# A change to a kernel

A Trainium2 kernel in raw Bass. Each change is traced through the code before it is run; then its result is given, and at the end why.

## The inputs

From the reference program:

~~~python
D_MODEL = 1024
BATCH = 1
SEQ = 512
DEPTH = 2
DEC_BATCH = 8
DEC_SEQ = 4
PAST_LEN = 256
PAGE_SIZE = 128
HEAD_DIM = 64
N_HEADS_A = 6
N_KV_A = 2
N_HEADS_B = 6
N_IDX_HEADS = 4
IDX_DIM = 64
TOPK_MAX = 256
POOL_WINDOWS = (2, 4, 8, 16)
N_POOL_GROUPS = 4
POOL_GROUP_DIM = 64
POOL_STATE = 15
WIDTH_A = N_HEADS_A * HEAD_DIM
WIDTH_KV_A = N_KV_A * HEAD_DIM
WIDTH_B = N_HEADS_B * HEAD_DIM
WIDTH_C = N_POOL_GROUPS * POOL_GROUP_DIM
MIX_WIDTH = WIDTH_A + WIDTH_B + WIDTH_C
IN_SPLITS = (WIDTH_A, WIDTH_KV_A, WIDTH_KV_A, N_IDX_HEADS * IDX_DIM, IDX_DIM, N_IDX_HEADS, WIDTH_B, WIDTH_B, WIDTH_B, WIDTH_C)
IN_WIDTH = sum(IN_SPLITS)
D_FF = 2816
CONV_WIDTH = 3
PLE_DIM = 256
ROPE_THETA = 10000.0
Q_BLOCK = 128
EPS = 1e-6
kernel_name = 'hybrid_dsa_stickbreak_pool_decoder_step'
~~~

The reference program's inputs, by name, type and shape:

~~~text
x_prompt: float32 [1, 512, 1024]
x_sample: float32 [8, 4, 1024]
cache_a_k: float32 [2, 20, 128, 2, 64]
cache_a_v: float32 [2, 20, 128, 2, 64]
cache_idx_k: float32 [2, 20, 128, 64]
cache_b_k: float32 [2, 20, 128, 6, 64]
cache_b_v: float32 [2, 20, 128, 6, 64]
state_pool: float32 [2, 8, 15, 256]
state_conv: float32 [2, 8, 2, 2816]
page_table: int32 [8, 2]
p_prompt: float32 [2, 1, 512, 256]
p_sample: float32 [2, 8, 4, 256]
g_attn: float32 [2, 1024]
w_in: float32 [2, 1024, 2372]
g_q_a: float32 [2, 64]
g_k_a: float32 [2, 64]
w_pool: float32 [2, 4, 64, 64]
pool_scale: float32 [2, 256]
w_out: float32 [2, 1024, 1024]
g_ffn: float32 [2, 1024]
w_up: float32 [2, 1024, 5632]
conv_w: float32 [2, 3, 2816]
conv_b: float32 [2, 2816]
w_down: float32 [2, 2816, 1024]
g_ple: float32 [2, 1024]
w_ple_gate: float32 [2, 1024, 1024]
w_ple_proj: float32 [2, 256, 1024]
~~~

## The kernel

This version passes the check below. Parts that the changes do not touch are left out, as marked.

~~~python
from contextlib import ExitStack
import concourse.bass as bass
import numpy as np
from concourse import mybir
F32 = mybir.dt.float32
F32R = mybir.dt.float32r
BF16 = mybir.dt.bfloat16
I32 = mybir.dt.int32
ALU = mybir.AluOpType
ACT = mybir.ActivationFunctionType
AX = mybir.AxisListType
P = 128
D = 1024
KD = D // P
LAYERS = 2
TP = 512
NB = 8
NS = 4
TS = NB * NS
T = TP + TS
HALF = T // 2
PAST = 256
PAGE = 128
NPAGES = NB * PAST // PAGE
NPOOL = NPAGES * 5 // 4
HD = 64
DFF = 2816
KF = DFF // P
PLE = 256
EPS = 1e-6
TOKW = [P, P, P, P, TS]
TILES = len(TOKW)
# ... lines 33 to 35 left out
U_IN, U_F, U_OUT, U_UP, U_DOWN, U_PROJ, U_GATE = 0, 12, 20, 28, 72, 96, 98
UNITS = 106
RAW, SPLIT = 4, 2
# ... lines 39 to 52 left out
ND = 960
V_ATTN, V_FFN, V_PLE, V_CW, V_CB, V_PS = 0, 8, 16, 24, 90, 112
NV = 114
# ... lines 56 to 98 left out
def build(nc, t_in, t_out):
    ctx = ExitStack()
    with ctx:
        def sb(name, shape, dt=F32, where=None):
            return (where or ctx).enter_context(nc.sbuf_tensor(name, shape, dt))
# ... lines 104 to 108 left out
        con_bf = sb("con_bf", [P, 4, P], BF16)
# ... lines 110 to 121 left out
        V = sb("V", [P, TILES, 512], F32, att)
        dcon = sb("dcon", [P, ND], F32, att)
# ... lines 124 to 182 left out
        IK = sb("IK", [P, NPAGES, HD], F32, dec)
# ... lines 184 to 186 left out
        st_d = sb("st_d", [96, 2, 4], F32, dec)
        bb_n = sb("bb_n", [TS, TS], BF16, dec)
        wic = sb("wic", [P, 1], F32, dec)
# ... lines 190 to 198 stand in the diff
        acc = sb("acc", [P, T], F32, ple)
        ple.close()
        edge = ExitStack()
        xy = sb("xy", [P, 5, D], F32, edge)
        mask = sb("mask", [P, 2 * P], F32, edge)
        edge.close()
        whole.close()
# ... lines 206 to 217 stand in the diff
        Cr = sb("Cr", [P, 2, T], F32, ffn)
        bH = sb("bH", [P, KD, T], F32R, ffn)
        bL = sb("bL", [P, KD, T], F32R, ffn)
        ffn.close()
        ps = ctx.enter_context(nc.psum_tensor("ps", [P, 8, 512], F32))
        per_layer = {}
        def sg(name, per=1):
# ... lines 225 to 231 stand in the diff
        w_ld = [sg(f"w_ld{s}", 0) for s in range(RAW)]
        w_hi, w_lo, w_used = sg("w_hi", UNITS), sg("w_lo", UNITS), sg("w_used", UNITS)
        vec_ld, vec_tr, vec_ev = sg("vec_ld", 6 * 16), sg("vec_tr"), sg("vec_ev")
        lay_ld = sg("lay_ld", 6 * 16)
        h_new = sg("h_new", 24)
        n_zero, n_sq, n_add, n_ss, n_rec = sg("n_zero", 3), sg("n_sq", 24), sg("n_add", 21), sg("n_ss", 3), sg("n_rec", 3)
        a_hi, a_lo = sg("a_hi", 24), sg("a_lo", 24)
# ... lines 239 to 259 left out
        ik_mm, ik_ev, ik_sc = sg("ik_mm", 2), sg("ik_ev", 2), sg("ik_sc", 1)
        kt_mm, kt_ev, kq_mm = sg("kt_mm", NPAGES), sg("kt_ev", NPAGES), sg("kq_mm", NPAGES)
# ... lines 262 to 264 left out
        vp_use, d_hi, d_lo = sg("vp_use", NPAGES), sg("d_hi", 2), sg("d_lo", 2)
        st_ld, st_tr, st_ev, g_zero = sg("st_ld", 16), sg("st_tr", 1), sg("st_ev", 1), sg("g_zero", 1)
        g_ev, g_pre, c_1, c_2, c_3 = sg("g_ev", KF), sg("g_pre", KF), sg("c_1", KF), sg("c_2", KF), sg("c_3", KF)
        s_g, s_r, s_mul = sg("s_g", KF), sg("s_r", KF), sg("s_mul", KF)
        v_mul, f_hi, f_lo, g_keep = sg("v_mul", KF), sg("f_hi", KF), sg("f_lo", KF), sg("g_keep", KF)
        p_ld, pp_tr, pp_hi, pp_lo = sg("p_ld", 32), sg("pp_tr", 1), sg("pp_hi", 3), sg("pp_lo", 3)
# ... lines 271 to 274 left out
        ident = con[:, C_ID:C_ID + P]
        ntri, nones, mean = con[:, C_NTRI:C_NTRI + P], con[:, C_NONE:C_NONE + P], con[:, C_ONE:C_ONE + P]
        eps, one = con[:, C_EPS:C_EPS + 1], con[:, C_1:C_1 + 1]
        id_bf, bb_bf, ba_bf = con_bf[:, 0, :], con_bf[:, 1, :], con_bf[:, 2, :]
        def hold(eng):
# ... lines 280 to 286 stand in the diff
        F_BANK = [1, 3, 5, 6, 6, 6, 6, 6]
        def act_at(of, f):
            return of[:, bass.ds(f, 1), :].rearrange("p o n -> p (o n)")
        def halves(ap2):
            return ap2.rearrange("p (h n) -> p h n", h=2)
        def psh(b):
            return ps[:, b:b + 2, 0:HALF]
# ... lines 294 to 297 left out
        def normed(i):
            return (aH, aL) if i % 3 == 0 else (bH, bL)
# ... lines 300 to 330 left out
        qim = a_tmp[:, :, :].rearrange("p a n -> p (a n)")[:, 0:NB * P].rearrange("p (b n) -> p b n", n=P)
        def k_page(pg):
            if pg == 0:
                return dcon[:, 0:512]
# ... lines 335 to 341 left out
                return VP[:, pg, :]
            return V[:, pg - 4, :] if pg < 8 else k_page(pg - 8)
        block = ctx.enter_context(nc.Block())
# ... lines 345 to 354 stand in the diff
                for name, row, n in (("g_attn", V_ATTN, KD), ("g_ffn", V_FFN, KD), ("g_ple", V_PLE, KD),
                                     ("conv_b", V_CB, KF), ("pool_scale", V_PS, 2)):
                    sp.dma_start(raw[row:row + n, :], t_in[name][L, :].rearrange("o (k p) -> (o k) p", p=P)).then_inc(vec_ld, 16)
                sp.dma_start(raw[V_CW:V_CW + 3 * KF, :], t_in["conv_w"][L, :, :].rearrange("o j (k p) -> (o j k) p", p=P)).then_inc(vec_ld, 16)
            for l in range(LAYERS):
                L = bass.ds(l, 1)
                def at(s, n):
                    return l * per_layer[s.name] + n
                def load_unit(u, i=0, per_turn=0):
                    sp.wait_ge(w_lo, at(w_lo, u + i * per_turn + 1))
                    hold(sp)
                    L = bass.ds(l + u // UNITS, 1)
                    slot = raw_slot(l, u)
                    raw = w_raw[slot]
                    u = u % UNITS
                    k8 = raw[:, :].rearrange("p (k n) -> p k n", k=8)
                    if u < U_F:
                        a, b = CHUNK[u // 4]
                        src = [(raw[:, :].rearrange("p (k n) -> p k n", k=2)[:, :, 0:b - a],
                                t_in["w_in"][L, 2 * P * (u % 4):2 * P * (u % 4 + 1), a:b].rearrange("o (k p) n -> p (o k) n", p=P))]
                    elif u < U_OUT:
                        c = F_COL[u - U_F]
                        src = [(k8, t_in["w_in"][L, :, c:c + P].rearrange("o (k p) n -> p (o k) n", p=P))]
                    elif u < U_UP:
                        m = u - U_OUT
                        w = t_in["w_out"][L, :, m * P:m * P + P]
                        src = [(k8[HD * n:HD * n + HD, 0:3, :],
                                w[:, 3 * HD * n:3 * HD * (n + 1), :].rearrange("o (j p) n -> p (o j) n", p=HD)) for n in range(2)]
                        src.append((k8[:, 3:8, :], w[:, 3 * P:, :].rearrange("o (k p) n -> p (o k) n", p=P)))
                    elif u < U_DOWN:
                        f2, val = (u - U_UP) // 2, (u - U_UP) % 2
                        cols = bass.ds(i * (P * per_turn // 2) + (f2 * P + val * DFF), P)
                        src = [(k8, t_in["w_up"][L, :, cols].rearrange("o (k p) n -> p (o k) n", p=P))]
                    elif u < U_PROJ:
# ... lines 389 to 391 left out
                        src = [(k8[:, 0:nk, :], t_in["w_down"][L, D * part_:D * part_ + nk * P, cols].rearrange("o (k p) n -> p (o k) n", p=P))]
                    elif u < U_GATE:
                        q = u - U_PROJ
                        src = [(raw[:, :].rearrange("p (k n) -> p k n", k=2),
                                t_in["w_ple_proj"][L, :, 512 * q:512 * q + 512].rearrange("o (k p) n -> p (o k) n", p=P))]
                    else:
                        cols = slice(P * (u - U_GATE), P * (u - U_GATE) + P)
                        src = [(k8, t_in["w_ple_gate"][L, :, cols].rearrange("o (k p) n -> p (o k) n", p=P))]
# ... lines 400 to 402 left out
                if l == 0:
                    for u in range(RAW):
                        load_unit(u)
                    sp.wait_ge(page_ld, 16)
                sp.wait_ge(h_new, at(h_new, KD))
                sp.dma_start(dcon[:], t_in["dcon"][:, 0:ND]).then_inc(lay_ld, 16)
                sp.dma_start(gains[:, 0, :], t_in["g_q_a"][L, :].rearrange("o d -> (o d)").partition_broadcast(P)).then_inc(lay_ld, 16)
                sp.dma_start(gains[:, 1, :], t_in["g_k_a"][L, :].rearrange("o d -> (o d)").partition_broadcast(P)).then_inc(lay_ld, 16)
                for m in range(2):
                    sp.dma_start(w_pool[:, m, :], t_in["w_pool"][L, 2 * m:2 * m + 2].rearrange("o h c d -> (o h c) d")).then_inc(lay_ld, 16)
                sp.dma_start(pst_tok[0:NB * 15, :], t_in["state_pool"][L].rearrange("o b r c -> (o b r) c")).then_inc(lay_ld, 16)
# ... lines 414 to 429 left out
                for pg in range(NPAGES):
                    r = page_number(pg)
                    sp.dma_start(IK[:, pg, :], t_in["cache_idx_k"][L, bass.ds(r, 1)].rearrange("o a p d -> (o a p) d")).then_inc(ik_ld, 16)
# ... lines 433 to 452 left out
                for pg in range(13, NPAGES):
# ... lines 454 to 463 left out
                    load_values(pg)
                for pg in range(8, NPAGES):
# ... lines 466 to 474 stand in the diff
                    load_unit(u)
# ... lines 476 to 488 stand in the diff
                sp.wait_ge(kv_out, at(kv_out, 10 * 16))
                hold(sp)
            for t in range(TILES):
                sp.wait_ge(y_ev, 2 * t + 2)
                if t < 4:
                    sp.dma_start(t_out["y_prompt"][0, P * t:P * t + P, :], xy[:, t, :]).then_inc(y_out, 16)
                else:
                    sp.dma_start(t_out["y_sample"].rearrange("b s d -> (b s) d"), xy[0:TS, 4, :]).then_inc(y_out, 16)
            sp.wait_ge(y_out, 16 * TILES)
        @block.gpsimd
        def _(pool):
            for l in range(LAYERS):
                L = bass.ds(l, 1)
                steps = Steps(l, POOL_STEPS)
                def at(s, n):
                    return l * per_layer[s.name] + n
                def store(name, t, inner, src, landed):
# ... lines 506 to 509 left out
                    pool.dma_start(to, src[0:TOKW[t]]).then_inc(landed, 16)
# ... lines 511 to 522 left out
                if l == 0:
                    pool.wait_ge(h_new, KD)
# ... lines 525 to 566 left out
                def pool_means(m):
# ... lines 568 to 575 left out
                    up, us = u_p[:, m, :], u_s[:, m, :, :]
                    def view(x):
                        return x[:, 0:UN], x[:, UN:].rearrange("p (b r) -> p b r", r=19)
                    src = (up, us)
                    for s in range(2 * m + 2):
# ... lines 581 to 588 left out
                        low, src = src, dst
                    for rows, s2 in ((slice(0, HD), low), (slice(HD, P), src)):
                        inv = con[rows, C_INVW + m:C_INVW + m + 1]
                        late, new = pooled[rows, m, 16:TP], pooled[rows, m, TP:].rearrange("p (b s) -> p b s", s=NS)
# ... lines 593 to 600 left out
                        ins = pool.tensor_tensor(pooled[rows, m, 0:16], first16[rows, :], up[rows, 15:31], ALU.subtract)
# ... lines 602 to 667 left out
        def _(act):
            for l in range(LAYERS):
                steps = Steps(l, ACT_STEPS)
                def at(s, n):
                    return l * per_layer[s.name] + n
                def copy(out, in_, scale=1.0):
                    return act.activation(out, in_, ACT.Copy, scale=scale)
                def split(u, i=0, per_turn=0):
# ... lines 676 to 680 left out
                    for a, b in cols:
                        ins = copy(w_H[u % SPLIT][:, a:b], w_raw[slot][:, a:b])
# ... lines 683 to 693 left out
                def root(i):
# ... lines 695 to 698 left out
                    for out, mean_sq, e in rows:
                        ins = act.activation(out, mean_sq, ACT.Ln, bias=e)
                    ins.then_inc(act_step, steps.step())
                    act.wait_ge(act_step, steps.value())
                    for out, mean_sq, e in rows:
                        ins = act.activation(out, out, ACT.Exp, scale=-0.5)
                    ins.then_inc(n_rec, 1)
                if l == 0:
                    act.wait_ge(vec_tr, 1)
                    for q in range(LAYERS):
                        ins = copy(vecT[q][:, :], ps[:, 2 + q, 0:NV])
# ... lines 710 to 729 left out
                def leave(c, t):
# ... lines 731 to 735 left out
                    src, r = ps[0:n, (5 * c + t) % 7, :], r_col[0:n, t:t + 1]
                    if c == 0:
                        if t == 0:
                            act.wait_ge(n_rec, at(n_rec, 1))
                        ins = copy(x_tok[0:n, t, :], src, r)
                    elif c == 1:
                        copy(V[0:n, t, 0:128], src[:, 0:128], r)
                        act.wait_ge(rope_ok, at(rope_ok, t + 1))
                        ins = copy(x_tok[0:n, t, 0:324], src[:, 128:452], r)
                    else:
                        ins = copy(V[0:n, t, 128:512], src[:, 0:384], r)
# ... lines 747 to 757 left out
                for m in range(2):
                    ins = copy(u_s[:, m, :, 0:15], ps[:, 7, 128 * m:128 * m + 120].rearrange("p (b r) -> p b r", r=15))
# ... lines 760 to 831 left out
                copy(aH[:, 5, 0:TP], ps[:, 5, :]).then_inc(b_hi, 1)
                keys_back(3)
                keys_back(4)
                def a_exp(u):
                    t, s = u // 3, u % 2
                    W = P * (t + 1)
# ... lines 838 to 844 left out
                def a_turned(u):
                    t, j = u // 3, u % 3
                    for n in range(2):
# ... lines 848 to 851 left out
                        copy(probT[:, 0:t + 1, n, j, :], ps[:, TURN_BANK[m % 3], 0:P * (t + 1)].rearrange("p (b q) -> p b q", q=P)).then_inc(pt_ev, 1)
                def a_hi_out(t):
                    act.wait_ge(o_mm, at(o_mm, t + 1))
                    copy(aH[:, 0:3, P * t:P * t + P], ps[:, 4, 0:384].rearrange("p (j q) -> p j q", q=P)).then_inc(o_hi, 1)
# ... lines 856 to 862 left out
                for q in range(2):
                    act.wait_ge(ik_mm, at(ik_mm, q + 1))
                    copy(KTi[:, 4 * q:4 * q + 4, :], ps[:, q, :].rearrange("p (b n) -> p b n", n=P)).then_inc(ik_ev, 1)
# ... lines 866 to 870 left out
                for pg in range(NPAGES):
                    act.wait_ge(kt_mm, at(kt_mm, pg + 1))
                    if pg >= 2:
                        act.wait_ge(kq_mm, at(kq_mm, pg - 1))
                    copy(KT[:, pg % 2, :], ps[:, 5 - pg % 2, :]).then_inc(kt_ev, 1)
                    if pg == 1:
                        act.wait_ge(ik_sc, at(ik_sc, 1))
# ... lines 878 to 891 left out
                act.activation(A_n[:, :], ps[0:TS, 0, 0:192], ACT.Exp).then_inc(d_A, 1)
                act.wait_ge(d_ptm, at(d_ptm, 1))
                for n in range(2):
# ... lines 895 to 908 stand in the diff
                    act.wait_ge(g_pre, at(g_pre, f + 1))
                    act.wait_ge(g_ev, at(g_ev, f + 1))
# ... lines 911 to 913 left out
                    act.wait_ge(g_keep, at(g_keep, f + 1))
                    act.activation(G[:, slot, 2:GW], Cv[:, slot, :], ACT.Sigmoid).then_inc(s_g, 1)
                    split(U_UP + uo + 3, i, per_turn)
                    act.wait_ge(v_mul, at(v_mul, f + 3))
                    copy(act_at(actH, f), a_tmp[:, slot, :]).then_inc(f_hi, 1)
                act.wait_ge(g_zero, at(g_zero, 1))
# ... lines 920 to 939 stand in the diff
                        if mm < 3:
                            act.wait_ge(pr_mm, at(pr_mm, 3 * q + mm + 1))
                        else:
                            act.wait_ge(w_used, at(w_used, U_PROJ + q + SPLIT + 1))
                        copy(halves(projT[:, m, :]), psh(PROJ_BANK[m % 3])).then_inc(pr_ev, 1)
                    split(U_PROJ + q + 2)
                    if q == 0:
                        root(2)
                for m in range(KD):
                    if m + 2 < KD or l + 1 < LAYERS:
# ... lines 950 to 952 left out
                    if m >= 1 and l + 1 < LAYERS:
                        norm_block(3, m - 1)
                if l + 1 < LAYERS:
                    norm_block(3, KD - 1)
                assert steps.n == ACT_STEPS, steps.n
        @block.vector
# ... lines 959 to 971 stand in the diff
                    dve.wait_ge(emb_tr, i + 1)
# ... lines 973 to 978 stand in the diff
                    return l * per_layer[s.name] + n
                def split(u, i=0, per_turn=0):
                    dve.wait_ge(w_hi, at(w_hi, u + i * per_turn + 1))
                    for a, b in unit_cols(u):
                        ins = dve.tensor_tensor(w_L[u % SPLIT][:, a:b], w_raw[raw_slot(l, u)][:, a:b],
                                                w_H[u % SPLIT][:, a:b].bitcast(F32), ALU.subtract)
                    ins.then_inc(w_lo, 1)
                def lo(out, full, hi):
                    return dve.tensor_tensor(out, full, hi.bitcast(F32), ALU.subtract)
# ... lines 988 to 1011 left out
                def rotate(t, heads, parts):
# ... lines 1013 to 1025 left out
                    for out, a0, a1, order in parts:
# ... lines 1027 to 1030 left out
                        ins = dve.tensor_tensor(out, i0, i1, ALU.add)
                    ins.then_inc(rope_ok, 1)
# ... lines 1033 to 1042 left out
                def weigh(t, e0, e1):
                    W = P * (t + 1)
                    sc = score_of(t)
                    for e in range(e0, e1):
                        n = 4 * (t - 1) + e
                        dve.wait_ge(i_relu, at(i_relu, n + 1))
                        if e == 0:
                            ins = dve.tensor_scalar(sc, relu_s[:, n % 2, 0:W], wi[:, t, 0:1], None, ALU.mult)
                        else:
                            dve.wait_ge(i_sc, at(i_sc, n))
                            ins = dve.scalar_tensor_tensor(sc, relu_s[:, n % 2, 0:W], wi[:, t, e:e + 1], sc, ALU.mult, ALU.add)
# ... lines 1054 to 1159 left out
                for m in range(2):
                    ins = dve.tensor_copy(u_c[:, m, :].rearrange("p (b r) -> p b r", r=15), u_s[:, m, :, NS:])
# ... lines 1162 to 1266 left out
                for n in range(2):
                    dve.wait_ge(d_hi, at(d_hi, n + 1))
                    lo(aL[:, 3 * n:3 * n + 3, TP:T], ps[:, 3 * n, 0:96].rearrange("p (j q) -> p j q", q=TS), aH[:, 3 * n:3 * n + 3, TP:T]).then_inc(d_lo, 1)
                for m in range(KD):
                    split(U_OUT + m + 2)
                    dve.wait_ge(w_used, at(w_used, U_OUT + m + SPLIT + 1))
                    dve.tensor_tensor(halves(hT[:, m, :]), halves(hT[:, m, :]), psh(2 * (m % 3)), ALU.add).then_inc(h_new, 1)
# ... lines 1274 to 1277 left out
                def ffn(slot, f, uo, i):
# ... lines 1279 to 1281 left out
                    dve.wait_ge(w_used, at(w_used, 2 * f + U_UP + SPLIT + 1))
# ... lines 1283 to 1285 left out
                    dve.tensor_tensor(g_s[:, :, 2:6], ps[:, b + 1, TP - HALF:HALF].rearrange("p (b s) -> p b s", s=NS),
                                      r_all[:, TP:T].rearrange("p (b s) -> p b s", s=NS), ALU.mult).then_inc(g_ev, 1)
# ... lines 1288 to 1291 left out
                    dve.scalar_tensor_tensor(Cv[:, slot, :], G[:, slot, 2:GW], vec_at(l, V_CW + 2 * KF, f), Cv[:, slot, :],
# ... lines 1293 to 1296 left out
                    dve.tensor_tensor(Cr[:, slot, TP:T].rearrange("p (b s) -> p b s", s=NS), Cr[:, slot, TP:T].rearrange("p (b s) -> p b s", s=NS),
                                      g_s[:, :, 2:6], ALU.mult).then_inc(s_mul, 1)
                    split(U_UP + uo + 3, i, 4)
                    dve.wait_ge(s_mul, at(s_mul, f + 1))
                    dve.wait_ge(w_used, at(w_used, 2 * f + U_UP + 1 + SPLIT + 1))
                    dve.tensor_tensor(halves(a_tmp[:, slot, :]), halves(Cr[:, slot, :]), psh(4 * slot + 2), ALU.mult).then_inc(v_mul, 1)
                    dve.wait_ge(f_hi, at(f_hi, f + 1))
                    lo(act_at(actL, f), a_tmp[:, slot, :], act_at(actH, f)).then_inc(f_lo, 1)
# ... lines 1305 to 1310 stand in the diff
                    dve.wait_ge(w_used, at(w_used, U_DOWN + 3 * m + 2 + SPLIT + 1))
# ... lines 1312 to 1329 stand in the diff
                    dve.tensor_copy(keep_tok[:, 512 * b:512 * b + w], ps[0:18, KEEP_BANK[b], 0:w]).then_inc(kp_ev, 1)
                split(U_PROJ + 2)
                split(U_PROJ + 3)
                dve.wait_ge(n_rec, at(n_rec, 3))
                for m in range(KD):
                    if m + 2 < KD or l + 1 < LAYERS:
                        split(U_GATE + m + 2)
                    dve.wait_ge(w_used, at(w_used, U_GATE + m + SPLIT + 1))
# ... lines 1338 to 1343 left out
                    dve.tensor_tensor(hT[:, m, :], hT[:, m, :], sig[:, m % 2, :], ALU.add).then_inc(h_new, 1)
                    if m >= 1 and l + 1 < LAYERS:
                        norm_low(3, m - 1)
                if l + 1 < LAYERS:
                    norm_low(3, KD - 1)
                assert steps.n == DVE_STEPS, steps.n
            for i in range(2 * TILES):
                t, b, n = i // 2, i % 2, TOKW[i // 2]
                dve.wait_ge(y_tr, i + 1)
                dve.tensor_copy(xy[0:n, t, 512 * b:512 * b + 512], ps[0:n, i % 8, :]).then_inc(y_ev, 1)
# ... lines 1354 to 1369 stand in the diff
                def tri_product(out, wh, wl, xh, xl, start, stop):
                    pe.matmul(out, wh, xh, start=start, stop=False)
                    pe.matmul(out, wh, xl, start=False, stop=False)
                    return pe.matmul(out, wl, xh, start=False, stop=stop)
                def dense(bank, u, blocks, xH, xL, first, last, c0=0, stride=P, norm_=None):
                    H, Lo = w_H[u % SPLIT], w_L[u % SPLIT]
                    for n, k in enumerate(blocks):
                        if norm_ is not None:
                            pe.wait_ge(a_lo, at(a_lo, 8 * norm_ + k + 1))
                        w = slice(c0 + stride * n, c0 + stride * n + P)
                        for half in range(2):
                            x = slice(HALF * half, HALF * half + HALF)
                            mm = tri_product(ps[:, bank + half, 0:HALF], H[:, w], Lo[:, w], xH[:, k, x], xL[:, k, x],
                                             first and n == 0, last and n == len(blocks) - 1)
                    return mm
                def square_sum(i):
                    of, last = squares(i), a_tmp[:, 1, :]
                    for n, x in enumerate((of[:, :], last)):
                        if n:
                            pe.wait_ge(n_sq, at(n_sq, 8 * i + 8))
                        else:
                            pe.wait_ge(n_add, at(n_add, 7 * i + 7))
                        for half in range(2):
                            mm = pe.matmul(ps[:, SUM_BANK[i] + half, 0:HALF], mean, x[:, HALF * half:HALF * half + HALF],
                                           start=n == 0, stop=n == 1, skip_group_check=True)
                        if i == 0:
                            for t in range(TILES):
                                mm = pe.matmul(ps[0:TOKW[t], 5, t:t + 1], x[:, P * t:P * t + TOKW[t]], mean[:, 0:1],
                                               start=n == 0 and t == 0, stop=n == 1, skip_group_check=True)
                    mm.then_inc(n_ss, 1)
                if l == 0:
                    pe.wait_ge(vec_ld, LAYERS * 6 * 16)
                    pe.wait_ge(h_new, KD)
# ... lines 1403 to 1425 left out
                for c in range(3):
                    w = CHUNK[c][1] - CHUNK[c][0]
                    for k in range(KD):
                        u = 4 * c + k // 2
                        pe.wait_ge(w_lo, at(w_lo, RAW + u + 1))
# ... lines 1431 to 1554 left out
                def a_logits(u):
                    t, j, s = u // 3, u % 3, u % 2
                    W = P * (t + 1)
# ... lines 1558 to 1620 left out
                def page_turn(pg):
# ... lines 1622 to 1624 left out
                    if pg >= 2:
                        pe.wait_ge(kt_ev, at(kt_ev, pg - 1))
# ... lines 1627 to 1629 left out
                    mm.then_inc(kt_mm, 1)
                def page_logits(pg):
                    b, p = pg // 2, pg % 2
                    kt = KT[:, pg % 2, :]
                    pe.wait_ge(kt_ev, at(kt_ev, pg + 1))
# ... lines 1635 to 1654 left out
                mm.then_inc(ik_sc, 1)
                pe.wait_ge(y_lo, at(y_lo, 2))
                for pg in range(NPAGES):
# ... lines 1658 to 1660 left out
                    if pg == 2:
                        pe.wait_ge(d_rel, at(d_rel, 1))
                        for e in range(4):
                            mm = pe.matmul(ps[0:TS, 6, 0:KEYS_S], ident[:, TS * e:TS * e + TS], rel_d[:, :], start=e == 0, stop=e == 3)
                        mm.then_inc(d_sum, 1)
                for n in range(2):
                    rows = slice(HD * n, HD * n + HD)
                    for j in range(3):
                        pe.matmul(ps[TS * j:TS * j + TS, 1 + n, PAST:KEYS_S], featT[rows, F_QA + j, TP:T], featT[rows, F_KA, TP:T],
                                  start=False, stop=True, skip_group_check=True)
                for j in range(3):
                    mm = pe.matmul(ps[0:TS, 0, 2 * TS * j:2 * TS * j + 2 * TS], featT[:, F_KB + j, TP:T], qbm[:, j, :, :],
# ... lines 1673 to 1675 left out
                mm.then_inc(d_new, 1)
                g = dict(start=False, stop=True, skip_group_check=True)
                pe.wait_ge(d_bias, at(d_bias, 1))
# ... lines 1679 to 1684 stand in the diff
                pe.matmul(z1, ntri, L1, **g)
                pe.matmul(z1, nones[0:TS, :], L_n[:, :], **g)
                pe.matmul(z0, ntri, L0, **g)
# ... lines 1688 to 1691 left out
                for n in range(2):
                    for p in range(2):
                        pe.transpose(ps[:, 5 + n, 96 * p:96 * p + 96], P_d[:, n, P * p:P * p + P], ident[0:96, 0:96])
                    mm = pe.transpose(ps[0:TS, 5 + n, 192:288], P_d[:, n, PAST:KEYS_S], ident[0:96, 0:96])
# ... lines 1696 to 1714 left out
                for pg in range(NPAGES):
                    b, p = pg // 2, pg % 2
                    v = v_page(pg)
                    for n in range(2):
# ... lines 1719 to 1724 stand in the diff
                    pe.wait_ge(w_lo, at(w_lo, RAW + u + 1))
# ... lines 1726 to 1754 stand in the diff
                        pe.wait_ge(w_lo, at(w_lo, RAW + u + 1))
                        if q == 0 and m >= 1:
                            pe.wait_ge(h_new, at(h_new, 2 * KD + m - 1))
                        if m == 0:
# ... lines 1759 to 1773 stand in the diff
                        mm = pe.transpose(ps[0:18, KEEP_BANK[b], P * (f % 4):P * (f % 4) + P], keepT[:, f, :], ident)
                    mm.then_inc(kp_tr, 1)
                pe.wait_ge(pp_lo, at(pp_lo, 3))
                for q in range(2):
                    u = U_PROJ + q
                    pe.wait_ge(w_lo, at(w_lo, RAW + u + 1))
                    for mm_ in range(4):
# ... lines 1781 to 1786 stand in the diff
                        mm.then_inc((w_used if mm_ == 3 else pr_mm), 1)
                    if q == 0:
                        square_sum(2)
                for m in range(KD):
                    u = U_GATE + m
                    pe.wait_ge(w_lo, at(w_lo, RAW + u + 1))
# ... lines 1793 to 1799 left out
                    dense(2 * (m % 3), u, range(KD), bH, bL, True, True, norm_=2 if m == 0 else None).then_inc(w_used, 1)
# ... lines 1801 to 1805 left out
            pe.wait_ge(h_new, KD + LAYERS * per_layer[h_new.name])
# ... lines 1807 to 1825 left out
def kernel(**inputs):
# ... lines 1827 to 1829 left out
    arrays, t_in, t_out = {}, {}, {}
    given = {name: np.ascontiguousarray(inputs[name]) for name in _INS}
    given["con"], given["dcon"] = shape_constants()
    for name, a in given.items():
        arrays[f"in_{name}"] = a
        t_in[name] = nc.dram_tensor(f"in_{name}", a.shape, mybir.dt.from_np(a.dtype), kind="ExternalInput").ap()
    for name, shape in _outputs():
        t_out[name] = nc.dram_tensor(f"out_{name}", shape, F32, kind="ExternalOutput").ap()
# ... lines 1838 to 1840 left out
~~~

## The check

Each version is built for the chip and then run in the instruction-level simulator with its race detector on. The run must end, and the outputs must be finite and agree with the reference within bounds. A version can fail by a data race, a semaphore race, a deadlock, NaN or inf, wrong values, a read of memory that it has not written, or a refusal by the build. The simulator fills memory that was never written with NaN and refuses most reads of bytes that still belong to an earlier tile.

## Change 1, to the kernel above

~~~diff
--- before.py
+++ after.py
@@ -190,9 +190,6 @@
         dec.close()
         att.close()
         ple = ExitStack()
-        p_tok = sb("p_tok", [P, TILES, PLE], F32, ple)
-        pH = sb("pH", [P, 2, T], F32R, ple)
-        pL = sb("pL", [P, 2, T], F32R, ple)
         projT = sb("projT", [P, KD, T], F32, ple)
         sig = sb("sig", [P, 2, T], F32, ple)
         keep_tok = sb("keep_tok", [2 + 2 * NB, DFF], F32, ple)
@@ -206,12 +203,17 @@
         ffn = ExitStack()
         actH = sb("actH", [P, KF, T], F32R, ffn)
         act_low = ExitStack()
-        sb("act_skip", [P, KF * T - DFF], F32, act_low)
+        sb("act_skip", [P, KF * T - DFF + 256], F32, act_low)
         st_tok = sb("st_tok", [2 * NB, DFF], F32, act_low)
         act_low.close()
         actL = sb("actL", [P, KF, T], F32R, ffn)
+        keepT = sb("keepT", [P, KF, 2 + 2 * NB], F32, ffn)
+        late = ExitStack()
+        p_tok = sb("p_tok", [P, TILES, PLE], F32, late)
+        pH = sb("pH", [P, 2, T], F32R, late)
+        pL = sb("pL", [P, 2, T], F32R, late)
+        late.close()
         stT = sb("stT", [P, KF, 2 * NB], F32, ffn)
-        keepT = sb("keepT", [P, KF, 2 + 2 * NB], F32, ffn)
         GW = 2 + TP + 6 * NB
         G = sb("G", [P, 2, GW], F32, ffn)
         Cv = sb("Cv", [P, 2, GW - 2], F32, ffn)
@@ -225,7 +227,8 @@
             s = ctx.enter_context(nc.semaphore(name))
             per_layer[s.name] = per
             return s
-        con_ld, x_ld, page_ld, con_cast = sg("con_ld"), sg("x_ld"), sg("page_ld"), sg("con_cast")
+        con_ld, page_ld, con_cast = sg("con_ld"), sg("page_ld"), sg("con_cast")
+        x_ld = [sg(f"x_ld{t}") for t in range(TILES)]
         emb_tr, y_tr, y_ev, y_out = sg("emb_tr"), sg("y_tr"), sg("y_ev"), sg("y_out")
         emb_ev = sg("emb_ev")
         unit_dmas = [3 if U_OUT <= u < U_UP else 1 for u in range(UNITS)]
@@ -280,7 +283,7 @@
             eng.sem_inc(held, 1)
         DOWN_BANK = [0, 4, 6, 4]
         SUM_BANK = [6, 6, 2]
-        PP_BANK, PROJ_BANK = [0, 1, 6], [0, 4, 6]
+        PP_BANK, PROJ_BANK = [2, 3, 1], [0, 4, 6]
         KEEP_BANK = [6, 7, 6, 7, 6, 7]
         SOFT_BANK = [0, 6]
         TURN_BANK = [2, 3, 5]
@@ -345,10 +348,11 @@
         @block.sync
         def _(sp):
             sp.dma_start(con[:], t_in["con"]).then_inc(con_ld, 16)
-            sp.dma_start(mask[:], t_in["dcon"][:, ND:]).then_inc(con_ld, 16)
+            for t in range(4):
+                sp.dma_start(xy[:, t, :], t_in["x_prompt"][0, P * t:P * t + P, :]).then_inc(x_ld[t], 16)
+            sp.dma_start(xy[0:TS, 4, :], t_in["x_sample"].rearrange("b s d -> (b s) d")).then_inc(x_ld[4], 16)
+            sp.dma_start(mask[:], t_in["dcon"][:, ND:]).then_inc(con_cast, 16)
             sp.dma_start(pages[:], t_in["page_table"].rearrange("b n -> (b n)").rearrange("(o n) -> o n", o=1)).then_inc(page_ld, 16)
-            sp.dma_start(xy[:, 0:4, :], t_in["x_prompt"].rearrange("o (t p) d -> p (o t) d", p=P)).then_inc(x_ld, 16)
-            sp.dma_start(xy[0:TS, 4, :], t_in["x_sample"].rearrange("b s d -> (b s) d")).then_inc(x_ld, 16)
             for l in range(LAYERS):
                 L = bass.ds(l, 1)
                 raw = vec_raw[l]
@@ -466,9 +470,9 @@
                     sp.wait_ge(kt_mm, at(kt_mm, pg - 7))
                     hold(sp)
                     load_values(pg)
-                sp.wait_ge(d_hi, at(d_hi, 2))
+                sp.wait_ge(ik_sc, at(ik_sc, 1))
                 hold(sp)
-                sp.wait_ge(d_lo, at(d_lo, 2))
+                sp.wait_ge(kt_mm, at(kt_mm, NPAGES))
                 hold(sp)
                 sp.dma_start(st_tok[:], t_in["state_conv"][L].rearrange("o b r c -> (o b r) c")).then_inc(st_ld, 16)
                 for u in range(U_OUT + RAW, U_UP):
@@ -476,13 +480,15 @@
                 with sp.Fori(0, KF // 2) as i:
                     for j in range(4):
                         load_unit(U_UP + j, i, 4)
-                for u in range(U_DOWN, U_PROJ + RAW):
+                for u in range(U_DOWN, U_DOWN + RAW):
                     load_unit(u)
-                sp.wait_ge(w_used, at(w_used, SPLIT + U_PROJ))
+                sp.wait_ge(s_mul, at(s_mul, KF))
+                hold(sp)
+                sp.wait_ge(g_keep, at(g_keep, KF))
                 hold(sp)
                 sp.dma_start(p_tok[:, 0:4, :], t_in["p_prompt"][L].rearrange("o b (t p) c -> p (o b t) c", p=P)).then_inc(p_ld, 16)
                 sp.dma_start(p_tok[0:TS, 4, :], t_in["p_sample"][L].rearrange("o b s c -> (o b s) c")).then_inc(p_ld, 16)
-                for u in range(U_PROJ + RAW, UNITS + (RAW if l + 1 < LAYERS else 0)):
+                for u in range(U_DOWN + RAW, UNITS + (RAW if l + 1 < LAYERS else 0)):
                     load_unit(u)
                 sp.wait_ge(kp_out, at(kp_out, 32))
                 hold(sp)
@@ -895,14 +901,14 @@
                     copy(PT_d[:, n, 0:2, :], ps[:, 5 + n, 0:192].rearrange("p (b q) -> p b q", q=96))
                     ins = copy(PT_d[0:TS, n, 2, :], ps[0:TS, 5 + n, 192:288])
                 ins.then_inc(d_pte, 1)
+                act.wait_ge(st_tr, at(st_tr, 1))
+                copy(stT[:, :, :], ps[:, 4, 0:KF * 2 * NB].rearrange("p (f b) -> p f b", b=2 * NB)).then_inc(st_ev, 1)
                 act.wait_ge(vp_use, at(vp_use, NPAGES))
                 for n in range(2):
                     copy(aH[:, 3 * n:3 * n + 3, TP:T], ps[:, 3 * n, 0:96].rearrange("p (j q) -> p j q", q=TS)).then_inc(d_hi, 1)
                 for m in range(KD):
                     split(U_OUT + m + 2)
                     norm_block(1, m)
-                act.wait_ge(st_tr, at(st_tr, 1))
-                copy(stT[:, :, :], ps[:, 5, 0:KF * 2 * NB].rearrange("p (f b) -> p f b", b=2 * NB)).then_inc(st_ev, 1)
                 root(1)
                 def ffn(slot, f, k, uo, i=0, per_turn=0):
                     split(U_UP + uo + 2, i, per_turn)
@@ -920,20 +926,22 @@
                 with act.Fori(0, KF // 2) as i:
                     for j in range(2):
                         ffn(j, 2 * i + j, j, 2 * j, i, 4)
+                def p_split():
+                    act.wait_ge(pp_tr, at(pp_tr, 1))
+                    for b in range(3):
+                        nt = 2 if b < 2 else 1
+                        src = ps[:, PP_BANK[b], 0:nt * 256].rearrange("p (t k q) -> p k t q", k=2, q=P)
+                        if b < 2:
+                            ins = copy(pH[:, :, 256 * b:256 * b + 256].rearrange("p k (t q) -> p k t q", q=P), src)
+                        else:
+                            ins = copy(pH[:, :, TP:T], ps[:, PP_BANK[b], 0:256].rearrange("p (k q) -> p k q", q=P)[:, :, 0:TS])
+                        ins.then_inc(pp_hi, 1)
                 for m in range(KD):
                     for q in range(3):
                         split(U_DOWN + 3 * m + q + 2)
                     norm_block(2, m)
-                act.wait_ge(pp_tr, at(pp_tr, 1))
-                for b in range(3):
-                    nt = 2 if b < 2 else 1
-                    n = nt * P if b < 2 else TS
-                    src = ps[:, PP_BANK[b], 0:nt * 256].rearrange("p (t k q) -> p k t q", k=2, q=P)
-                    if b < 2:
-                        ins = copy(pH[:, :, 256 * b:256 * b + 256].rearrange("p k (t q) -> p k t q", q=P), src)
-                    else:
-                        ins = copy(pH[:, :, TP:T], ps[:, PP_BANK[b], 0:256].rearrange("p (k q) -> p k q", q=P)[:, :, 0:TS])
-                    ins.then_inc(pp_hi, 1)
+                    if m == 5:
+                        p_split()
                 for q in range(2):
                     for mm in range(4):
                         m = 4 * q + mm
@@ -959,13 +967,11 @@
         def _(dve):
             dve.sem_inc(w_lo, RAW)
             dve.sem_inc(v_mul, 2)
-            dve.wait_ge(con_ld, 32)
+            dve.wait_ge(con_ld, 16)
             dve.tensor_copy(con_bf[:, 0, :], ident)
             for j in range(3):
                 dve.tensor_copy(id3_bf[:, TS * j:TS * j + TS], con[0:TS, C_ID:C_ID + TS])
             dve.tensor_scalar(con_bf[:, 3, :], ident, 0.0, None, ALU.mult)
-            dve.tensor_copy(con_bf[:, 1, :], mask[:, 0:P])
-            dve.tensor_copy(con_bf[:, 2, :], mask[:, P:2 * P]).then_inc(con_cast, 1)
             for t in range(TILES):
                 for b in range(2):
                     i, n = 2 * t + b, TOKW[t]
@@ -973,6 +979,9 @@
                     ins = dve.tensor_copy(hT[:, 4 * b:4 * b + 4, P * t:P * t + n],
                                           ps[:, i % 8, :].rearrange("p (k q) -> p k q", q=P)[:, :, 0:n])
                     ins.then_inc((emb_ev if i < 2 else h_new), 1)
+            dve.wait_ge(con_cast, 16)
+            dve.tensor_copy(con_bf[:, 1, :], mask[:, 0:P])
+            dve.tensor_copy(con_bf[:, 2, :], mask[:, P:2 * P]).then_inc(con_cast, 1)
             for l in range(LAYERS):
                 steps = Steps(l, DVE_STEPS)
                 def at(s, n):
@@ -1305,6 +1314,18 @@
                 with dve.Fori(0, KF // 2) as i:
                     for j in range(2):
                         ffn(j, 2 * i + j, 2 * j, i)
+                def p_low():
+                    for b in range(3):
+                        dve.wait_ge(pp_hi, at(pp_hi, b + 1))
+                        if b < 2:
+                            q = slice(256 * b, 256 * b + 256)
+                            for k in range(2):
+                                ins = lo(pL[:, k, q].rearrange("p (t q) -> p t q", q=P),
+                                         ps[:, PP_BANK[b], :].rearrange("p (t k q) -> p k t q", k=2, q=P)[:, k],
+                                         pH[:, k, q].rearrange("p (t q) -> p t q", q=P))
+                        else:
+                            ins = lo(pL[:, :, TP:T], ps[:, PP_BANK[b], 0:256].rearrange("p (k q) -> p k q", q=P)[:, :, 0:TS], pH[:, :, TP:T])
+                        ins.then_inc(pp_lo, 1)
                 for m in range(KD):
                     for q in range(3):
                         split(U_DOWN + 3 * m + q + 2)
@@ -1312,18 +1333,9 @@
                     dve.tensor_tensor(halves(hT[:, m, :]), halves(hT[:, m, :]), psh(DOWN_BANK[m % 4]), ALU.add).then_inc(h_new, 1)
                     if m >= 1:
                         norm_low(2, m - 1)
+                    if m == 6:
+                        p_low()
                 norm_low(2, KD - 1)
-                for b in range(3):
-                    dve.wait_ge(pp_hi, at(pp_hi, b + 1))
-                    if b < 2:
-                        q = slice(256 * b, 256 * b + 256)
-                        for k in range(2):
-                            ins = lo(pL[:, k, q].rearrange("p (t q) -> p t q", q=P),
-                                     ps[:, PP_BANK[b], :].rearrange("p (t k q) -> p k t q", k=2, q=P)[:, k],
-                                     pH[:, k, q].rearrange("p (t q) -> p t q", q=P))
-                    else:
-                        ins = lo(pL[:, :, TP:T], ps[:, PP_BANK[b], 0:256].rearrange("p (k q) -> p k q", q=P)[:, :, 0:TS], pH[:, :, TP:T])
-                    ins.then_inc(pp_lo, 1)
                 def keep_out(b):
                     dve.wait_ge(kp_tr, at(kp_tr, b + 1))
                     w = 512 if b < 5 else 256
@@ -1354,16 +1366,17 @@
         @block.tensor
         def _(pe):
             pe.sem_inc(w_used, SPLIT)
-            pe.wait_ge(con_ld, 32)
-            pe.wait_ge(x_ld, 32)
+            pe.wait_ge(con_ld, 16)
             for i in range(2 * TILES):
                 t, b, n = i // 2, i % 2, TOKW[i // 2]
+                if b == 0:
+                    pe.wait_ge(x_ld[t], 16)
                 if i >= 8:
                     pe.wait_ge(emb_ev, i - 7)
                 for k in range(4):
                     mm = pe.transpose(ps[:, i % 8, P * k:P * k + n], xy[0:n, t, P * (4 * b + k):P * (4 * b + k) + P], ident[0:n, 0:n])
                 mm.then_inc(emb_tr, 1)
-            pe.wait_ge(con_cast, 1)
+            pe.wait_ge(con_cast, 17)
             for l in range(LAYERS):
                 def at(s, n):
                     return l * per_layer[s.name] + n
@@ -1679,6 +1692,12 @@
                 for n in range(2):
                     mm = pe.matmul(ps[0:96, 1 + n, 0:KEYS_S], id3_bf[:, :], bias_d[:, :], **g)
                 mm.then_inc(d_log, 1)
+                pe.wait_ge(kt_ev, at(kt_ev, NPAGES))
+                pe.wait_ge(st_ld, at(st_ld, 16))
+                hold(pe)
+                for f in range(KF):
+                    mm = pe.transpose(ps[:, 4, 16 * f:16 * f + 16], st_tok[:, P * f:P * f + P], ident[0:16, 0:16])
+                mm.then_inc(st_tr, 1)
                 pe.wait_ge(d_sp, at(d_sp, 1))
                 L0, L1 = L_d[:, 0:192], L_d[:, 192:384]
                 z0, z1, zn = ps[:, 3, 0:192], ps[:, 3, 192:384], ps[0:TS, 0, 0:192]
@@ -1719,6 +1738,7 @@
                         out = ps[HD * n:HD * n + HD, 0, 0:96].rearrange("p (j b s) -> p j b s", b=NB, s=NS)[:, :, b, :]
                         mm = pe.matmul(out, v[:, HD * n:HD * n + HD], PT_d[:, n, p, :].rearrange("p (j b s) -> p j b s", b=NB, s=NS)[:, :, b, :], **g)
                     mm.then_inc(vp_use, 1)
+                pe.wait_ge(st_ev, at(st_ev, 1))
                 pe.wait_ge(d_lo, at(d_lo, 2))
                 for m in range(KD):
                     u = U_OUT + m
@@ -1726,29 +1746,24 @@
                     if m >= 3:
                         pe.wait_ge(h_new, at(h_new, KD + m - 2))
                     dense(2 * (m % 3), u, range(KD), aH, aL, True, True).then_inc(w_used, 1)
-                pe.wait_ge(st_ld, at(st_ld, 16))
-                pe.wait_ge(h_new, at(h_new, KD + 6))
-                hold(pe)
-                for f in range(KF):
-                    mm = pe.transpose(ps[:, 5, 16 * f:16 * f + 16], st_tok[:, P * f:P * f + P], ident[0:16, 0:16])
-                mm.then_inc(st_tr, 1)
-                square_sum(1)
-                pe.wait_ge(st_ev, at(st_ev, 1))
-                pe.wait_ge(h_new, at(h_new, KD + 7))
-                hold(pe)
-                with pe.Fori(0, KF // 2) as i:
+                def up(i, first=False):
                     for j in range(4):
                         n = 4 * i + j
                         pe.wait_ge(w_lo, at(w_lo, RAW + U_UP + n + 1))
-                        if j % 2 == 0:
+                        if j % 2 == 0 and not first:
                             pe.wait_ge(v_mul, at(v_mul, 2 * i + j // 2 + 1))
-                        if j == 3:
+                        if j == 3 and first:
                             pe.wait_ge(n_rec, at(n_rec, 2))
-                        dense(2 * j, j, range(KD), bH, bL, True, True, norm_=1 if j == 0 else None).then_inc(w_used, 1)
+                        if first and j < 3:
+                            pe.wait_ge(h_new, at(h_new, KD + (6, 7, 8)[j]))
+                        dense(2 * j, j, range(KD), bH, bL, True, True, norm_=1 if first and j == 0 else None).then_inc(w_used, 1)
+                        if first and j == 0:
+                            square_sum(1)
+                up(0, True)
+                with pe.Fori(1, KF // 2) as i:
+                    up(i)
                 pe.wait_ge(v_mul, at(v_mul, KF - 2 + 3))
                 hold(pe)
-                for b in range(2, 4):
-                    pe.matmul(ps[:, b, 0:HALF], con_bf[:, 3, :], con_bf[:, :, :].rearrange("p a n -> p (a n)")[:, 0:HALF], start=True, stop=True)
                 for m in range(KD):
                     for q in range(3):
                         u = U_DOWN + 3 * m + q
@@ -1759,15 +1774,16 @@
                             hold(pe)
                             pe.wait_ge(f_lo, at(f_lo, 8 * q + DOWN_K[q]))
                         dense(DOWN_BANK[m % 4], u, range(8 * q, 8 * q + DOWN_K[q]), actH, actL, q == 0, q == 2).then_inc(w_used, 1)
-                pe.wait_ge(p_ld, at(p_ld, 32))
-                pe.wait_ge(h_new, at(h_new, 3 * KD - 1))
-                hold(pe)
-                for t in range(TILES):
-                    n = TOKW[t]
-                    for k in range(2):
-                        c = 256 * (t % 2) + P * k
-                        mm = pe.transpose(ps[:, PP_BANK[t // 2], c:c + n], p_tok[0:n, t, P * k:P * k + P], ident[0:n, 0:n])
-                mm.then_inc(pp_tr, 1)
+                    if m == 5:
+                        pe.wait_ge(p_ld, at(p_ld, 32))
+                        pe.wait_ge(v_mul, at(v_mul, KF + 2))
+                        hold(pe)
+                        for t in range(TILES):
+                            n = TOKW[t]
+                            for k in range(2):
+                                c = 256 * (t % 2) + P * k
+                                mm = pe.transpose(ps[:, PP_BANK[t // 2], c:c + n], p_tok[0:n, t, P * k:P * k + P], ident[0:n, 0:n])
+                        mm.then_inc(pp_tr, 1)
                 pe.wait_ge(g_keep, at(g_keep, KF))
                 def keep_turn(b):
                     for f in range(4 * b, min(4 * b + 4, KF)):
@@ -1781,6 +1797,8 @@
                         m = 4 * q + mm_
                         if m >= 3:
                             pe.wait_ge(pr_ev, at(pr_ev, m - 2))
+                        elif m == 0:
+                            pe.wait_ge(h_new, at(h_new, 3 * KD - 1))
                         elif m == 1:
                             pe.wait_ge(h_new, at(h_new, 3 * KD))
                         mm = dense(PROJ_BANK[m % 3], u, range(2), pH, pL, True, True, c0=P * mm_, stride=512)
~~~

### Trace

1. The hunks in order.
- SBUF: `p_tok`, `pH`, `pL` move from `ple` to a `late` stack over `stT`/`G`/`Cv`/`Cr`; `act_skip` grows by 256 words; `keepT` goes before `stT`.
- Semaphores: `x_ld` becomes five; `con_cast` takes a 16 from the mask DMA and a 1 from DVE.
- `PP_BANK` becomes [2, 3, 1].
- SP: input loads split; `st_tok` waits on `ik_sc` and `kt_mm`; `p_tok` loads after `s_mul` and `g_keep`.
- ACT: `stT` copy moves earlier, to bank 4; `p_split` runs at m == 5.
- DVE: mask casts follow the embedding; `p_low` runs at m == 6.
- PE: per-tile `x_ld` waits; state transposes move earlier, to bank 4; the first up trip is peeled as `up(0, True)`; the filler matmuls go; PP transposes run at m == 5; projection m == 0 gains an `h_new` wait.

2. `con_cast`. Can a wait be met by the wrong increment? DVE waits 16 before adding its own 1, so only the full DMA count meets 16. PE's 17 needs both. Each `x_ld[t]` has one DMA and one threshold. These close.

3. Mask lifetime. The casts now follow the embedding copies that bring `h_new` to 8, and SP starts `dcon` and other loads at `h_new` >= 8. Could one of those land on `mask`? If V begins the region, V takes 10240 bytes and `dcon` 3840, ending at 14080, while `mask` begins after the 20480 bytes of `xy`. The tensors beyond `dcon` are left out, so a hazard cannot be shown here.

4. `late` layout, bytes from the start of `p_tok`, behind `keepT`: `p_tok` 0–5120, `pH` 5120–9472, `pL` 9472–13824. `stT` is 0–1408, `G` to 5904, `Cv` to 10400, `Cr` to 14752. `late` stays below `bH`. The load of `p_tok` touches `stT` and `G`; it waits for `s_mul` KF, the last gated product, and `g_keep` KF. `pH` and `pL` come after PE has waited `v_mul` KF+2, so the last `Cr` read is past. `st_tok` now ends 1024 bytes into `keepT`, which is written only in the FFN, after `st_ev`. No fault is visible in this layout.

5. State transposes. The last page, 15, is read from bank `5 - 1` = 4; `pe.wait_ge(kt_ev, at(kt_ev, NPAGES))` frees that bank. Output product m = 2 reuses banks 4 and 5, and `pe.wait_ge(st_ev, ...)` stands before it. Closed.

6. PP transposes at m == 5 use bank 1, which down block m = 4 also used (`DOWN_BANK[0]` = 0, so banks 0 and 1). The m = 5 wait is 2*KD + 4, which covers adds 0 to 3 only. Is add 4 ordered? PE needs `w_lo` for unit U_DOWN+17; DVE makes it as `split(U_DOWN + 3 * m + q + 2)` at m = 5, q = 0, after add 4 in its queue. The Trainium skill states VectorE is strict FIFO, so this closes. `p_low` waits on `pp_hi`, ACT on `pp_tr`, and PE needs only earlier work, so there is no cycle. Projection m = 0 has `pp_lo` and `h_new` 3*KD - 1; m = 1 has 3*KD.

7. SP order. Units U_DOWN to U_DOWN+3 load before the `s_mul` wait. DVE reaches the final `s_mul` needing splits only up to U_DOWN, already loaded. No deadlock.

8. The peeled up trip. Output products used banks `2 * (m % 3)`: m = 5 on 4–5, m = 6 on 0–1, m = 7 on 2–3. DVE increments `h_new` once per add. The loop's `pe.wait_ge(h_new, at(h_new, KD + m - 2))` at m = 3 asks KD+1, add 0, so add m gives KD+m+1. In layer 0 add 5 gives 14, add 6 gives 15, add 7 gives 16.
The new lines wait `KD + (6, 7, 8)[j]`. For j = 0 that is 14, and `dense(2 * j, ...)` then writes banks 0 and 1 with `start`. Add 6, which reads `psh(0)`, banks 0 and 1, completes only at 15. The removed code waited KD+7 before this write.

9. Does another wait order it? `w_lo` for unit U_UP = 28: DVE does `split(U_OUT + m + 2)` at m = 6, giving 28, before its `w_used` wait and add 6. So `w_lo` implies add 5 only. The `norm_=1` wait for k = 0 is `a_lo` 9, the low part of block 0; the wait for block 7 stands only before k = 7, after the first matmuls have overwritten bank 0. The lines placing `norm_low(1, ...)` are left out; the printed down loop issues the matching call one block behind, and ACT's printed loop runs `norm_block(1, m)` per block. `square_sum(1)`, whose `n_add` and `n_sq` waits formerly came first, now follows j = 0. Output m = 7 waits KD+5. Nothing printed covers add 6.

10. The other trips: j = 1 on banks 2–3 needs 16 and asks 15, but the k = 7 wait of j = 0 has covered add 7. j = 2 on 4–5 needs 14 and asks 16. j = 3 on 6–7 waits `n_rec` after the sum. These close.

11. Forecast: PE's first up product can write PSUM banks 0 and 1 while DVE still reads output block m = 6 from them. PE's m = 7 product usually leaves time, so values may survive, but no semaphore orders the pair, and the Trainium skill calls such same-bank access by two engines a collision. The race detector should report it; the unseen `norm_low` placement and mask neighbours are the remaining doubt.

Verdict before the run: it fails with a data race (chance of passing: 13 in 100).

### Result

The version failed with a data race.

~~~text
PsumBankConflict: PSUM bank conflict (core 0): PE WRITE(ps) and the earlier DVE READ(ps) both use PSUM bank 0, partitions 0-31, and nothing orders them: the earlier instruction is DVE instruction #400 and engine PE is only synchronized with DVE instructions through #399.
Prior Instruction I-5812 : DVE TensorTensor wait:S[w_used]>=29 out=[dt.float32@hT_set+3264:[[4352, 128], [1, 544]]] in=[dt.float32@hT_set+3264:[[4352, 128], [1, 544]], dt.float32@ps_set:[[4096, 128], [512, 2], [1, 272]]] op=AluOpType.add  update:S[h_new]++1
Current Instruction I-9491 :  PE Matmult wait:S[a_lo]>=9 out=[dt.float32@ps_set:[[4096, 128], [1, 272]]] in=[dt.float32r@bH_set:[[4352, 128], [1, 272]], dt.float32r@w_H0_set:[[1024, 128], [1, 128]]] start_tensor_calc=True stop_tensor_calc=False tile_size=(128, 128) tile_position=(0, 0) 
~~~

## Trying a fix

Step 8 found this. PE's `a_lo>=9` matmul is the first of `up(0, True)`; DVE's `w_used>=29` read is add m = 6. `KD + 6` misses that add. Banks 0–1 need `KD + 7`, banks 2–3 `KD + 8`; banks 4–5 are then covered.

~~~diff
--- before.py
+++ after.py
@@ -1756,5 +1756,5 @@
                             pe.wait_ge(n_rec, at(n_rec, 2))
                         if first and j < 3:
-                            pe.wait_ge(h_new, at(h_new, KD + (6, 7, 8)[j]))
+                            pe.wait_ge(h_new, at(h_new, KD + (7, 8, 8)[j]))
                         dense(2 * j, j, range(KD), bH, bL, True, True, norm_=1 if first and j == 0 else None).then_inc(w_used, 1)
                         if first and j == 0:
~~~

At j = 0 the wait now counts add 6, and at j = 1 add 7, so both bank pairs are free before `start`. Those adds need only output products that PE has already issued, so no cycle appears, and later `h_new` increments follow on DVE. The remaining risk is a second fault past this point: the `late` buffers, the early PP transposes or layer 1, where unprinted lines matter. The printed waits there recount correctly, so passing is likely. Chance of passing: 83 in 100.

The patched version passed the check.

The pass confirms that `KD + 7` before the first up product orders add 6 ahead of PE's write; the patched version was not run on a chip. The patch makes the missing order and keeps the peeled trip. "Banks 2–3 `KD + 8`" may be more order than needed: step 10 holds that the k = 7 wait of j = 0 already covers add 7, and no run tested the old `KD + 7` at j = 1 with j = 0 mended.

## Why change 1 failed

The rule comes from the message and from the Trainium skill's page on PSUM: two engines' accesses to one bank and quadrant must be ordered. Before the change, `square_sum(1)` and then the wait for KD + 7 stood ahead of every up product.

On a chip an overlap would raise `PSUM_COLLISION` and spoil the read, so harm is possible; how often is not run.

The trace in hindsight. The forecast was right, and steps 8 and 9 decided it. Step 9 left open where `norm_low(1, ...)` stands; the message settles only that the first matmul's wait for `a_lo` does not order add 6. Step 10's closing of j = 1 by the k = 7 wait rests on left-out lines. The mask layout in step 3 also rested on unseen lines. That layout and the early `keepT` bytes of step 4 remain in the patched version, which met no fault there in the simulator. Step 11's "usually leaves time" is a guess that no run tested.

To carry over. When a loop's first trip is peeled and one full wait is split into per-bank thresholds, compute for each bank which access by another engine comes last and the semaphore value after it, then check that a wait before the first write reaches that value, or that another wait before that write, on any semaphore, implies that access is done.
